# Per-block columns for the gated-delta output RMS statistics shared by ScalarE, GpSimd and VectorE

A Trainium2 kernel in raw Bass, reviewed for correctness before it was run.

## The reference

~~~python
import jax
import jax.numpy as jnp
from jax import lax
import numpy as np
D_MODEL = 1024
BATCH = 1
SEQ = 256
DEPTH = 2
CHUNK = 64
N_MIXERS = 2
RMS_EPS = 1e-6
SWA_WINDOW = 128
SWA_CHUNKS = SWA_WINDOW // CHUNK
A_HEADS = 16
A_KV_HEADS = 4
A_GROUP = A_HEADS // A_KV_HEADS
A_HEAD_DIM = 64
A_Q_DIM = A_HEADS * A_HEAD_DIM
A_KV_DIM = A_KV_HEADS * A_HEAD_DIM
A_QKV_DIM = A_Q_DIM + 2 * A_KV_DIM
B_QK_HEADS = 8
B_V_HEADS = 16
B_HEAD_DIM = 128
B_QK_DIM = B_QK_HEADS * B_HEAD_DIM
B_V_DIM = B_V_HEADS * B_HEAD_DIM
B_CONV_DIM = 2 * B_QK_DIM + B_V_DIM
B_IN_DIM = B_CONV_DIM + B_V_DIM + 2 * B_V_HEADS
CONV_WIDTH = 4
D_FF_DENSE = 2816
N_EXPERTS = 8
TOP_K = 2
D_FF_EXPERT = 3584
kernel_name = 'hybrid_swa_sink_gdn_moe_trunk'
def rmsnorm(x, g):
    xf = x.astype(jnp.float32)
    y = xf * lax.rsqrt(jnp.mean(xf * xf, axis=-1, keepdims=True) + RMS_EPS)
    return (y * g.astype(jnp.float32)).astype(x.dtype)
def l2norm(x):
    return x * lax.rsqrt(jnp.sum(x * x, axis=-1, keepdims=True) + RMS_EPS)
def alibi_slopes():
    return jnp.exp2(-8.0 * jnp.arange(1, A_HEADS + 1, dtype=jnp.float32) / A_HEADS)
def chunk_band(t, nc):
    pad = [(0, 0)] * t.ndim
    parts = []
    for back in range(SWA_CHUNKS - 1, -1, -1):
        pad[1] = (back, 0)
        parts.append(jnp.pad(t, pad)[:, :nc])
    return jnp.concatenate(parts, axis=2)
def swa_sink_attention(h, w_qkv, b_qkv, sinks, w_o):
    bsz, seq, _ = h.shape
    nc = seq // CHUNK
    kb_len = SWA_CHUNKS * CHUNK
    qkv = h @ w_qkv + b_qkv
    q, k, v = jnp.split(qkv, [A_Q_DIM, A_Q_DIM + A_KV_DIM], axis=-1)
    q = q.reshape(bsz, nc, CHUNK, A_KV_HEADS, A_GROUP, A_HEAD_DIM)
    k = k.reshape(bsz, nc, CHUNK, A_KV_HEADS, A_HEAD_DIM)
    v = v.reshape(bsz, nc, CHUNK, A_KV_HEADS, A_HEAD_DIM)
    k_band = chunk_band(k, nc)
    v_band = chunk_band(v, nc)
    scores = jnp.einsum('bnqhgd,bnkhd->bhgnqk', q, k_band).astype(jnp.float32) * (A_HEAD_DIM ** -0.5)
    qi = jnp.arange(CHUNK)[:, None]
    kj = jnp.arange(kb_len)[None, :]
    dist = jnp.abs(qi + (SWA_CHUNKS - 1) * CHUNK - kj).astype(jnp.float32)
    slopes = alibi_slopes().reshape(A_KV_HEADS, A_GROUP, 1, 1, 1)
    scores = scores - slopes * dist
    key_chunk = jnp.arange(nc)[:, None] + kj // CHUNK - (SWA_CHUNKS - 1)
    valid = (key_chunk >= 0)[:, None, :]
    scores = jnp.where(valid, scores, -jnp.inf)
    sink = sinks.astype(jnp.float32).reshape(A_KV_HEADS, A_GROUP, 1, 1, 1)
    m = jnp.maximum(jnp.max(scores, axis=-1, keepdims=True), sink)
    p = jnp.exp(scores - m)
    probs = p / (jnp.sum(p, axis=-1, keepdims=True) + jnp.exp(sink - m))
    out = jnp.einsum('bhgnqk,bnkhd->bnqhgd', probs.astype(v.dtype), v_band)
    return out.reshape(bsz, seq, A_Q_DIM) @ w_o
def causal_depthwise_conv(x, w):
    k_w, ch = w.shape
    return lax.conv_general_dilated(x, w[:, None, :], window_strides=(1,), padding=[(k_w - 1, 0)],
                                    dimension_numbers=('NWC', 'WIO', 'NWC'), feature_group_count=ch)
def chunk_gated_delta_rule(q, k, v, beta, g):
    bsz, seq, nh, dk = q.shape
    dv = v.shape[-1]
    nc = seq // CHUNK
    def to_chunks(t):
        return t.reshape(bsz, nc, CHUNK, nh, -1).transpose(0, 3, 1, 2, 4)
    q, k, v = to_chunks(q), to_chunks(k), to_chunks(v)
    beta = beta.reshape(bsz, nc, CHUNK, nh).transpose(0, 3, 1, 2)
    gc = jnp.cumsum(g.reshape(bsz, nc, CHUNK, nh).transpose(0, 3, 1, 2), axis=-1)
    causal = jnp.tril(jnp.ones((CHUNK, CHUNK), dtype=bool))
    strict = jnp.tril(jnp.ones((CHUNK, CHUNK), dtype=bool), k=-1)
    decay = jnp.exp(jnp.where(causal, gc[..., :, None] - gc[..., None, :], -jnp.inf))
    k_beta = k * beta[..., None]
    a_low = jnp.where(strict, jnp.einsum('bhnid,bhnjd->bhnij', k_beta, k) * decay, 0.0)
    eye = jnp.eye(CHUNK, dtype=q.dtype)
    t_inv = lax.linalg.triangular_solve(eye + a_low, jnp.broadcast_to(eye, a_low.shape),
                                        left_side=True, lower=True, unit_diagonal=True)
    u = t_inv @ (v * beta[..., None])
    w = t_inv @ (k_beta * jnp.exp(gc)[..., None])
    attn_intra = jnp.einsum('bhnid,bhnjd->bhnij', q, k) * decay
    q_dec = q * jnp.exp(gc)[..., None]
    g_last = gc[..., -1]
    k_tail = k * jnp.exp(g_last[..., None] - gc)[..., None]
    def step(state, inp):
        q_n, u_n, w_n, a_n, kt_n, gl_n = inp
        v_new = u_n - w_n @ state
        o_n = q_n @ state + a_n @ v_new
        state = state * jnp.exp(gl_n)[..., None, None] + jnp.swapaxes(kt_n, -1, -2) @ v_new
        return state, o_n
    xs = tuple(jnp.moveaxis(t, 2, 0) for t in (q_dec, u, w, attn_intra, k_tail, g_last))
    state0 = jnp.zeros((bsz, nh, dk, dv), dtype=q.dtype)
    _, o = lax.scan(step, state0, xs)
    return o.transpose(1, 0, 3, 2, 4).reshape(bsz, seq, nh, dv)
def gated_deltanet(h, w_in, conv_w, a_log, dt_bias, norm_g, w_o):
    bsz, seq, _ = h.shape
    proj = h @ w_in
    qkv, z, b, a = jnp.split(proj, [B_CONV_DIM, B_CONV_DIM + B_V_DIM, B_CONV_DIM + B_V_DIM + B_V_HEADS], axis=-1)
    qkv = jax.nn.silu(causal_depthwise_conv(qkv, conv_w)).astype(jnp.float32)
    q, k, v = jnp.split(qkv, [B_QK_DIM, 2 * B_QK_DIM], axis=-1)
    rep = B_V_HEADS // B_QK_HEADS
    q = jnp.repeat(l2norm(q.reshape(bsz, seq, B_QK_HEADS, B_HEAD_DIM)) * (B_HEAD_DIM ** -0.5), rep, axis=2)
    k = jnp.repeat(l2norm(k.reshape(bsz, seq, B_QK_HEADS, B_HEAD_DIM)), rep, axis=2)
    v = v.reshape(bsz, seq, B_V_HEADS, B_HEAD_DIM)
    beta = jax.nn.sigmoid(b.astype(jnp.float32))
    g = -jnp.exp(a_log.astype(jnp.float32)) * jax.nn.softplus(a.astype(jnp.float32) + dt_bias.astype(jnp.float32))
    o = chunk_gated_delta_rule(q, k, v, beta, g)
    o = o * lax.rsqrt(jnp.mean(o * o, axis=-1, keepdims=True) + RMS_EPS) * norm_g.astype(jnp.float32)
    o = o * jax.nn.silu(z.astype(jnp.float32).reshape(bsz, seq, B_V_HEADS, B_HEAD_DIM))
    return o.reshape(bsz, seq, B_V_DIM).astype(h.dtype) @ w_o
def swiglu(h, w_gate, w_up, w_down):
    return (jax.nn.silu(h @ w_gate) * (h @ w_up)) @ w_down
def moe_swiglu(h, w_router, w_gate, w_up, w_down):
    bsz, seq, dm = h.shape
    t = h.reshape(-1, dm)
    logits = (t @ w_router).astype(jnp.float32)
    top_v, top_i = lax.top_k(logits, TOP_K)
    gates = jax.nn.softmax(top_v, axis=-1)
    comb = jnp.sum(jax.nn.one_hot(top_i, N_EXPERTS, dtype=jnp.float32) * gates[..., None], axis=1)
    comb = comb.astype(t.dtype)
    out = jnp.zeros_like(t)
    for e in range(N_EXPERTS):
        out = out + comb[:, e:e + 1] * swiglu(t, w_gate[e], w_up[e], w_down[e])
    return out.reshape(bsz, seq, dm)
def setup_inputs(seed: int = 0) -> dict:
    key = jax.random.key(seed)
    ks = jax.random.split(key, 24)
    n_a = (DEPTH + 1) // 2
    n_b = DEPTH // 2
    f32 = jnp.float32
    def w(k, shape, fan_in):
        return jax.random.normal(k, shape, f32) * (fan_in ** -0.5)
    dt = jnp.exp(jax.random.uniform(ks[9], (n_b, B_V_HEADS), f32, np.log(1e-3), np.log(1e-1)))
    return {
        'x': jax.random.normal(ks[0], (BATCH, SEQ, D_MODEL), f32),
        'norm_g': 1.0 + 0.02 * jax.random.normal(ks[1], (DEPTH, 2, D_MODEL), f32),
        'final_norm_g': 1.0 + 0.02 * jax.random.normal(ks[2], (D_MODEL,), f32),
        'attn_w_qkv': w(ks[3], (n_a, D_MODEL, A_QKV_DIM), D_MODEL),
        'attn_b_qkv': 0.02 * jax.random.normal(ks[4], (n_a, A_QKV_DIM), f32),
        'attn_sinks': 0.5 * jax.random.normal(ks[5], (n_a, A_HEADS), f32),
        'attn_w_o': w(ks[6], (n_a, A_Q_DIM, D_MODEL), A_Q_DIM),
        'dn_w_in': w(ks[7], (n_b, D_MODEL, B_IN_DIM), D_MODEL),
        'dn_conv_w': w(ks[8], (n_b, CONV_WIDTH, B_CONV_DIM), CONV_WIDTH),
        'dn_a_log': jnp.log(jax.random.uniform(ks[10], (n_b, B_V_HEADS), f32, 1.0, 16.0)),
        'dn_dt_bias': dt + jnp.log(-jnp.expm1(-dt)),
        'dn_norm_g': 1.0 + 0.02 * jax.random.normal(ks[11], (n_b, B_HEAD_DIM), f32),
        'dn_w_o': w(ks[12], (n_b, B_V_DIM, D_MODEL), B_V_DIM),
        'ffn_w_gate': w(ks[13], (n_a, D_MODEL, D_FF_DENSE), D_MODEL),
        'ffn_w_up': w(ks[14], (n_a, D_MODEL, D_FF_DENSE), D_MODEL),
        'ffn_w_down': w(ks[15], (n_a, D_FF_DENSE, D_MODEL), D_FF_DENSE),
        'moe_w_router': w(ks[16], (n_b, D_MODEL, N_EXPERTS), D_MODEL),
        'moe_w_gate': w(ks[17], (n_b, N_EXPERTS, D_MODEL, D_FF_EXPERT), D_MODEL),
        'moe_w_up': w(ks[18], (n_b, N_EXPERTS, D_MODEL, D_FF_EXPERT), D_MODEL),
        'moe_w_down': w(ks[19], (n_b, N_EXPERTS, D_FF_EXPERT, D_MODEL), D_FF_EXPERT),
    }
def reference(x, norm_g, final_norm_g, attn_w_qkv, attn_b_qkv, attn_sinks, attn_w_o,
              dn_w_in, dn_conv_w, dn_a_log, dn_dt_bias, dn_norm_g, dn_w_o,
              ffn_w_gate, ffn_w_up, ffn_w_down,
              moe_w_router, moe_w_gate, moe_w_up, moe_w_down):
    for i in range(DEPTH):
        j = i // N_MIXERS
        h = rmsnorm(x, norm_g[i, 0])
        if i % N_MIXERS == 0:
            x = x + swa_sink_attention(h, attn_w_qkv[j], attn_b_qkv[j], attn_sinks[j], attn_w_o[j])
        else:
            x = x + gated_deltanet(h, dn_w_in[j], dn_conv_w[j], dn_a_log[j], dn_dt_bias[j], dn_norm_g[j], dn_w_o[j])
        h = rmsnorm(x, norm_g[i, 1])
        f = i // 2
        if i % 2 == 0:
            x = x + swiglu(h, ffn_w_gate[f], ffn_w_up[f], ffn_w_down[f])
        else:
            x = x + moe_swiglu(h, moe_w_router[f], moe_w_gate[f], moe_w_up[f], moe_w_down[f])
    return rmsnorm(x, final_norm_g)
_drawn_inputs = setup_inputs
def setup_inputs(seed=0):
    import zlib
    import numpy as np
    out = dict(_drawn_inputs(seed))
    spreads = {}
    factors = {}
    for name, (base, spread) in spreads.items():
        noise = np.random.default_rng([zlib.crc32(name.encode()), seed]).standard_normal(out[name].shape)
        drawn = base * np.exp(spread * noise) if base else spread * noise
        out[name] = jnp.asarray(drawn.astype(out[name].dtype))
    for name, factor in factors.items():
        out[name] = (out[name] * factor).astype(out[name].dtype)
    return out
~~~

## The kernel before

This version failed with a data race:

~~~text
RaceCondition: Single-core race (core 0)
WRITE(par_56) without proper synchronization with prior op READ(par_56) which is DVE instruction #262, but this WRITE is only synchronized with DVE instructions through #261.
Prior Instruction I-2324 : DVE TensorTensor wait:S[rs_ready]>=5 out=[dt.float32@otmp_94_set:[[512, 128], [1, 512]]] in=[dt.float32@bank0_set:[[512, 128], [1, 512]], dt.float32@par_56_set+692:[[964, 128], [1, 4], [0, 128]]] op=AluOpType.mult  update:S[dve_chain]++1
Current Instruction I-623 :  PL TensorTensor wait:S[mean_ready]>=6 out=[dt.float32@par_56_set+692:[[964, 128], [1, 4]]] in=[dt.float32@par_56_set+700:[[964, 128], [1, 4]], dt.float32@par_56_set+4:[[964, 128], [1, 4]]] op=AluOpType.pow  update:S[rs_ready]++1
~~~

Parts that the change does not touch are left out, as marked.

~~~python
from contextlib import ExitStack
import numpy as np
import concourse.bass as bass
from concourse import mybir
ALU = mybir.AluOpType
ACT = mybir.ActivationFunctionType
F32 = mybir.dt.float32
F32R = mybir.dt.float32r
I32 = mybir.dt.int32
U32 = mybir.dt.uint32
AX_X = mybir.AxisListType.X
P = 128
SEQ = 256
TB = SEQ // P
D = 1024
KT = D // P
EPS = 1e-6
CHUNK = 64
NCH = SEQ // CHUNK
HEADS, KV_HEADS, HD = 16, 4, 64
QKV = (HEADS + 2 * KV_HEADS) * HD
PAIRS = HEADS // 2
DFF = 2816
QK_DIM, V_DIM, BH = 1024, 2048, 128
LEVELS = 7
VH = 16
GROUPS = 4
GH = VH // GROUPS
IN_DIM = 2 * QK_DIM + 2 * V_DIM + 2 * VH
NE = 8
FFE = 3584
ECH = FFE // 512
BIG = 1e30
PANEL = 2048
RAW, SPLIT = 6, 3
TABLE = {}
# ... lines 37 to 62 left out
def trunk(nc, x, norm_g, final_norm_g, w_qkv, b_qkv, sinks, w_o, w_in, conv_w, a_log, dt_bias, dn_norm_g,
          dn_w_o, f_gate, f_up, f_down, w_router, e_gate, e_up, e_down, tab, ali, out):
    sems = {}
    psum = [nc.alloc_psum_tensor(f"bank{n}", [P, 512], F32) for n in range(8)]
    bank = [b[:, :] for b in psum]
    base = (nc.sbuf_base + 63) // 64 * 64
    KB = 1024
# ... lines 70 to 76 left out
    X = at("X", TB * D, 112)[:, :].rearrange("p (b d) -> p b d", b=TB)
    tabs = at("tabs", 13 * P, 120)
    par = at("par", 964, 128)
    S = at("S", GH * BH, 131.875)[:, :].rearrange("p (h d) -> p h d", h=GH)
# ... lines 81 to 105 left out
    A = eight("A", 56)
    dT, T = eight("dT", 60), eight("T", 60)
    dA, TT = eight("dA", 64), eight("TT", 64)
    gm, Pm = eight("gm", 68), eight("Pm", 68)
    vnew = at("vnew", GH * BH, W0 + 0)[:, :].rearrange("p (h d) -> p h d", h=GH)
    osq = at("osq", 512, W0 + 8)
    otmp = at("otmp", 512, W0 + 10)
# ... lines 113 to 137 left out
    g32, beta, gc, egc, ebeta, etail, sa, sb_ = (small(2 * VH) for _ in range(8))
    r8, ss8 = small(8), small(8)
    lg, top, oh1, oh2, tmp8, msk = (small(TB * NE) for _ in range(6))
    pos, cmb = (small(TB * (NE + 1)).rearrange("p (b e) -> p b e", b=TB) for _ in range(2))
# ... lines 142 to 145 left out
    npass = at("npass", 1, 131.8125, I32)
    ngain = at("ngain", BH, W0 + 72)
    cwrow = at("cwrow", P, 131.875)
    grow = at("grow", P, 132.875, parts=4 * KT)
# ... lines 150 to 152 left out
    with ExitStack() as ctx:
        def sem(name):
            if name not in sems:
                sems[name] = ctx.enter_context(nc.semaphore(name))
# ... lines 157 to 172 left out
        P_WO = len(panels)
        for c in range(4):
            rows(w_o, c * 256)
        P_FFN = len(panels)
        FCH = DFF // 256
# ... lines 178 to 183 left out
        P_IN = len(panels)
# ... lines 185 to 189 left out
        P_DNO = len(panels)
        for c in range(V_DIM // 256):
            rows(dn_w_o, c * 256)
        P_MOE = len(panels)
        EP = 6 * ECH
# ... lines 195 to 209 left out
        SPLIT_AFTER = (3, 4, 5, 6, 6, 7, 7)
# ... lines 211 to 219 left out
        def _(sp):
# ... lines 221 to 261 left out
            def down_panels(e, it, local, c):
                rows_ = e_down.rearrange("e r n -> (e r) n")
                for half in range(2):
                    src = rows_[bass.ds(e * FFE + (c * 512 + half * 256), 256), :].unsqueeze(0)
                    expert_panel(e, it, local + half, src.rearrange("a (k p) n -> p (a k) n", p=P))
            def head(e, it):
# ... lines 268 to 280 left out
                        chunk_panel(sp, it, c, 4 + i, e_down[bass.ds(e, 1), bass.ds(c * 512 + (i * 256 - 512), 256), :])
                down_panels(e, it, EP - 2, ECH - 1)
            head(0, 0)
            sp.wait_ge(sem("npass_ready"), 1)
            passes = sp.value_load(npass[0:1, 0:1], min_val=1, max_val=2)
            turns = passes * NE
            with sp.Fori(0, turns - 1) as it:
                e, following = sp.snap(it % NE), sp.snap((it + 1) % NE)
                body(e, it)
                head(following, it + 1)
            body(NE - 1, turns - 1)
            sp.wait_ge(sem("h_ready"), 1)
            sp.dma_start(gain3[:, :], final_norm_g.rearrange("(a d) -> a d", a=1).partition_broadcast(P)[:, 0]).then_inc(gain_loaded, 16)
            sp.wait_ge(sem("h_ready"), 2)
            sp.dma_start(out[0].rearrange("(b p) d -> p b d", p=P), H3).then_inc(sem("out_stored"), 16)
            sp.wait_ge(sem("out_stored"), 16)
        @block.gpsimd
        def _(pool):
            pool.memset(halfneg, -0.5).then_inc(sem("pool_const"), 1)
            pool.wait_ge(sem("pool_const"), 1)
            def rsqrt(dst, src, n, asked, count, scale):
                pool.wait_ge(sem(asked), count)
                pool.tensor_scalar(src, src, scale, EPS, ALU.mult, ALU.add).then_inc(sem("mean_ready"), 1)
                powers[0] += 1
                pool.wait_ge(sem("mean_ready"), powers[0])
                pool.tensor_tensor(dst, src, halfneg[:, 0:n], ALU.pow).then_inc(sem("rs_ready"), 1)
            powers = [0]
            def spread_g(g):
                for b in range(TB):
                    f_ = g32[:, b * VH + g * GH:b * VH + g * GH + GH].unsqueeze(2).broadcast_to([P, GH, P])
                    c_ = tb_("tri").unsqueeze(1).broadcast_to([P, GH, P])
                    i = pool.tensor_tensor(gm[:, 4 * b:4 * b + 4, :], c_, f_, ALU.mult)
                i.then_inc(sem("gm_ready"), 1)
            for m in range(3):
                rsqrt(rs, ms, 2, "ms_ready", m + 1, 1.0 / D)
            pool.wait_ge(sem("gate_dve"), 2)
            spread_g(0)
            for g in range(GROUPS):
                rsqrt(r8, ss8, 8, "sq_ready", 3 * g + 1, 1.0)
                pool.wait_ge(sem("qkn_ready"), g + 1)
                for src0, dst, fac in ((0, qdec, egc), (2, kbe, ebeta), (2, ktail, etail)):
                    for b in range(TB):
                        s_ = qk[:, 4 * b + src0:4 * b + src0 + 2, :].unsqueeze(2).broadcast_to([P, 2, 2, P])
                        f_ = fac[:, b * VH + g * GH:b * VH + g * GH + GH].rearrange("p (k r) -> p k r", r=2)
                        f_ = f_.unsqueeze(3).broadcast_to([P, 2, 2, P])
                        d_ = dst[:, 4 * b:4 * b + 4, :].rearrange("p (k r) f -> p k r f", r=2)
                        i = pool.tensor_tensor(d_, s_, f_, ALU.mult)
                    i.then_inc(sem("scaled"), 1)
                pool.wait_ge(sem("A_ready"), g + 1)
                for lv in range(1, LEVELS):
                    o = off0 if lv % 2 else off1
                    if lv >= 3:
                        pool.wait_ge(sem("P_psum"), (g * (LEVELS - 1) + lv - 2) * 2)
                    m_ = tb_(f"level{lv}").unsqueeze(1).broadcast_to([P, 8, P])
                    pool.tensor_tensor(o, A, m_, ALU.mult).then_inc(sem("off_ready"), 1)
                pool.wait_ge(sem("z_ready"), g + 1)
                for b in range(TB):
                    z_ = oall[:, b, g * 512:(g + 1) * 512].rearrange("p (h d) -> p h d", h=GH)
                    i = pool.tensor_tensor(z_, z_, ngain[:, :].unsqueeze(1).broadcast_to([P, GH, BH]), ALU.mult)
                i.then_inc(sem("zg_ready"), 1)
                if g + 1 < GROUPS:
                    pool.wait_ge(sem("dTT_psum"), 2 * (LEVELS - 1) * (g + 1))
                    spread_g(g + 1)
                for b in range(TB):
                    rsqrt(r8[:, 0:4], ss8[:, 0:4], 4, "sq_ready", 3 * g + 2 + b, 1.0 / BH)
            for m in range(2):
                rsqrt(rs, ms, 2, "ms_ready", 4 + m, 1.0 / D)
        @block.scalar
        def _(act):
            chain = [0]
            def link(i):
                chain[0] += 1
                i.then_inc(sem("act_chain"), 1)
                act.wait_ge(sem("act_chain"), chain[0])
            def hi(n, v):
                act.wait_ge(landed[n % RAW], 16 * (v // RAW + 1))
                if v >= SPLIT:
                    act.wait_ge(panel_used, v - SPLIT + 1)
                act.copy(slot(whi, n, SPLIT), slot(raw, n, RAW)).then_inc(hi_ready, 1)
            hi_panels = Split(hi)
            def split_hi(norm):
                for j in range(4):
                    act.wait_ge(sem("hT_psum"), 4 * norm + j + 1)
                    for k in range(2 * j, 2 * j + 2):
                        i = act.activation(xhi[:, k * SEQ:(k + 1) * SEQ], bank[j][:, k % 2 * SEQ:(k % 2 + 1) * SEQ],
                                           ACT.Copy, scale=gcol[:, norm * KT + k:norm * KT + k + 1])
                    i.then_inc(sem("xhi_ready"), 1)
                for b in range(TB):
                    i = act.activation(squares[:, b, :], X[:, b, :], ACT.Square, accum_out=ms[:, b:b + 1])
                i.then_inc(sem("ms_ready"), 1)
            act.wait_ge(sem("gcol_ready"), 1)
            act.wait_ge(x_loaded, 16)
            split_hi(0)
            hi_panels.upto(P_WO - 1)
            act.wait_ge(sem("qkv_ready"), 3)
            act.copy(vsh[HD:P, 0, :], qkv[0:HD, 0, QKV - 256:])
            act.copy(vsh[0:HD, 1, :], qkv[HD:P, 0, QKV - 256:])
            act.copy(vsh[HD:P, 1, :], qkv[0:HD, 1, QKV - 256:]).then_inc(sem("vsh_ready"), 1)
            for f in range(10):
                act.wait_ge(sem("head_psum"), f + 1)
                if f < 2:
                    src = bank[f % 4][0:HD, :].rearrange("p (h t) -> p h t", h=2)
                    dst = kT[:, 2 * f:2 * f + 2, CHUNK:]
                else:
                    src = bank[f % 4][0:HD, :].rearrange("p (h n q) -> p h n q", h=2, n=NCH)
                    dst = qT[:, :, 2 * f - 4:2 * f - 2, :].rearrange("p n h q -> p h n q")
                act.copy(dst, src).then_inc(sem("head_sb"), 1)
            hi_panels.upto(P_WO + 2)
            def exps(n):
                act.wait_ge(sem("max_ready"), n + 1)
                act.activation(es[n % 2], es[n % 2], ACT.Exp)
                for j in range(PAIRS):
                    s_ = sc[:, n % 2, j * P:(j + 1) * P]
                    i = act.activation(s_, s_, ACT.Exp, bias=nm[n % 2][:, j:j + 1], scale=1.0, accum_out=ssum[n % 2][:, j:j + 1])
                i.then_inc(sem("exp_ready"), 1)
            def probs_T(n):
                act.wait_ge(sem("pT_psum"), n + 1)
                if n:
                    act.wait_ge(sem("oT_psum"), n)
                for h in range(2):
                    i = act.copy(pT[:, 4 * h:4 * h + 4, :], bank[h].rearrange("p (j c) -> p j c", j=4))
                i.then_inc(sem("pT_ready"), 1)
            def attended_hi(n):
                act.wait_ge(sem("oT_psum"), n + 1)
                o_ = bank[2 + n % 2].rearrange("p (j t) -> p j t", j=PAIRS)
                act.copy(xhi[:, :].rearrange("p (j t) -> p j t", j=PAIRS)[:, :, n * CHUNK:(n + 1) * CHUNK], o_)\
                    .then_inc(sem("oThi_ready"), 1)
            exps(0)
            for n in range(NCH):
# ... lines 410 to 416 left out
            split_hi(1)
            act.wait_ge(sem("rs_ready"), 2)
            for c in range(FCH + 1):
                if c < FCH:
# ... lines 421 to 430 left out
            split_hi(2)
            act.wait_ge(sem("rs_ready"), 3)
            act.wait_ge(phase_b_params, 32)
            act.copy(hhi[:, 0:256], wba[:, :]).then_inc(sem("wba_hi"), 1)
# ... lines 435 to 464 left out
                hi_panels.upto(P_IN + 2 * part + 4)
                if part == 0:
                    gate_sums()
            for g in range(GROUPS):
                nxt = P_IN + 6 * (g + 1)
                more = g + 1 < GROUPS
                for t in range(8):
                    if t % 4 == 0:
                        act.wait_ge(sem("ch_psum"), 2 * g + t // 4 + 1)
                    act.activation(cvall[:, t, :], conv_src(t), ACT.Copy, scale=tap(g, t, 3)).then_inc(sem("tap_ready"), 1)
                projected(g, 2)
                hi_panels.upto(nxt + 2)
                act.wait_ge(sem("conv_ready"), 2 * g + 1)
                act.activation(cvall[:, 0:4, :], cvall[:, 0:4, :], ACT.Silu).then_inc(sem("convs_ready"), 1)
                act.wait_ge(sem("back_psum"), 2 * g + 1)
                for n in range(8):
                    i = act.activation(qkT[:, n, :], bank[4 + n // 4][:, n % 4 * P:(n % 4 + 1) * P], ACT.Square,
                                       accum_out=ss8[:, n:n + 1])
                i.then_inc(sem("sq_ready"), 1)
                for b in range(TB):
                    i = act.copy(qk[:, 4 * b:4 * b + 4, :], four(4 + b))
                i.then_inc(sem("qk_ready"), 1)
                act.wait_ge(sem("conv_ready"), 2 * g + 2)
                act.activation(cvall[:, 4:8, :], cvall[:, 4:8, :], ACT.Silu).then_inc(sem("convs_ready"), 1)
                if more:
                    projected(g + 1, 0)
                act.wait_ge(sem("dec_ready"), g + 1)
                act.activation(dA, dA, ACT.Exp, scale=-1.0)
                act.activation(dT, dT, ACT.Exp).then_inc(sem("decay_ready"), 1)
                act.wait_ge(sem("qkT_psum"), g + 1)
                for b in range(TB):
                    i = act.copy(qkT[:, 4 * b:4 * b + 4, :], four(b))
                i.then_inc(sem("qkT_ready"), 1)
                act.wait_ge(sem("qdT_psum"), g + 1)
                for b in range(TB):
                    i = act.copy(qdecT[:, 4 * b:4 * b + 4, :], four(4 + b))
                i.then_inc(sem("qdT_ready"), 1)
                for b in range(TB):
                    act.wait_ge(sem("TT0_psum"), 2 * g + b + 1)
                    act.copy(TT[:, 4 * b:4 * b + 4, :], four(b)).then_inc(sem("TT0_ready"), 1)
                if more:
                    hi_panels.upto(nxt + SPLIT_AFTER[0])
                for lv in range(1, LEVELS):
                    u = g * (LEVELS - 1) + lv - 1
                    for b in range(TB):
                        act.wait_ge(sem("P_psum"), 2 * u + b + 1)
                        act.copy(Pm[:, 4 * b:4 * b + 4, :], four(2 + b)).then_inc(sem("P_ready"), 1)
                    if lv < LEVELS - 1:
                        v_ = g * (LEVELS - 2) + lv - 1
                        for b in range(TB):
                            act.wait_ge(sem("T_psum"), 2 * v_ + b + 1)
                            act.copy(T[:, 4 * b:4 * b + 4, :], four(b)).then_inc(sem("T_ready"), 1)
                    if more:
                        if lv == 2:
                            projected(g + 1, 1)
                        hi_panels.upto(nxt + SPLIT_AFTER[lv])
                act.wait_ge(sem("wT_psum"), g + 1)
                for b in range(TB):
                    i = act.copy(wT[:, 4 * b:4 * b + 4, :], four(4 + b))
                i.then_inc(sem("wT_ready"), 1)
                for b in range(TB):
                    act.wait_ge(sem("v_psum"), g * TB + b + 1)
                    act.copy(vnew, bank[2].rearrange("p (h d) -> p h d", h=GH)).then_inc(sem("v_ready"), 1)
                    act.wait_ge(sem("o_psum"), g * TB + b + 1)
                    if b:
                        act.wait_ge(sem("rs_ready"), 3 + 3 * g + 2)
                    for h in range(GH):
                        i = act.activation(osq[:, h * P:(h + 1) * P], bank[b][:, h * P:(h + 1) * P], ACT.Square,
                                           accum_out=ss8[:, h:h + 1])
                    i.then_inc(sem("sq_ready"), 1)
                    if more:
                        hi_panels.upto(nxt + 7 + b)
            hi_panels.upto(P_DNO + 2)
            for f in range(8):
                act.wait_ge(sem("on_psum"), f + 1)
                if f >= 4:
                    act.wait_ge(panel_used, P_DNO + f - 4 + 1)
                act.copy(xhi[:, (f % 4) * 512:(f % 4 + 1) * 512], bank[f % 4]).then_inc(sem("onhi_ready"), 1)
                hi_panels.upto(P_DNO + f + 2)
            hi_panels.upto(P_MOE - 1)
            act.wait_ge(sem("h_ready"), 1)
            act.copy(h2hi, H3).then_inc(sem("h2hi_ready"), 1)
            for j in range(4):
                act.wait_ge(sem("hT_psum"), 13 + j)
                act.copy(hTf[:, 2 * j:2 * j + 2, :], bank[j].rearrange("p (k t) -> p k t", k=2)).then_inc(sem("hTf_ready"), 1)
            act.wait_ge(sem("route_dve"), 1)
            act.activation(e2[:, 0:2], e2[:, 0:2], ACT.Exp).then_inc(sem("route_act"), 1)
            act.wait_ge(sem("npass_ready"), 1)
            passes = act.value_load(npass[0:1, 0:1], min_val=1, max_val=2)
            def ehi(it, local, more=0):
                n = P_MOE + local
                act.wait_ge(landed[n % RAW], it * (16 * EP // RAW) + more * 16 + 16 * (n // RAW + 1))
                act.wait_ge(panel_used, it * EP + more * 6 + (n - SPLIT + 1))
                act.copy(slot(whi, n, SPLIT), slot(raw, n, RAW)).then_inc(hi_ready, 1)
            def silu(it, local, more=0):
                act.wait_ge(panel_used, it * EP + more * 6 + (P_MOE + local + 1))
                act.activation(sil[:, :], bank[0], ACT.Silu).then_inc(sem("esil_ready"), 1)
            def hidden_hi(u):
                act.wait_ge(sem("ehT_psum"), u + 1)
                act.copy(hhi[:, :], bank[2]).then_inc(sem("ehhi_ready"), 1)
            def gathered_hi(done):
                for h in range(2):
                    act.wait_ge(sem("gath_psum"), done + (h + 1))
                    act.copy(xhi[:, h * 512:(h + 1) * 512], bank[6 + h]).then_inc(sem("gxhi_ready"), 1)
            def output_hi(it):
                act.wait_ge(panel_used, it * EP + P_MOE)
                for h in range(2):
                    i = act.copy(yhi[:, h * 512:(h + 1) * 512], bank[3 + h])
                i.then_inc(sem("yhi_ready"), 1)
            act.wait_ge(sem("zeroed"), 1)
            gathered_hi(0)
            with act.Fori(0, passes) as q:
                with act.Fori(0, NE) as e:
                    it = q * NE + e
                    for i in range(3):
                        ehi(it, i)
                    output_hi(it)
                    for i in range(3, 6):
                        ehi(it, i)
                    silu(it, 3)
                    hidden_hi(it * ECH)
                    act.wait_ge(sem("selT_psum"), it + 1)
                    act.copy(selT[:, :], bank[6][:, 0:256]).then_inc(sem("selT_ready"), 1)
                    for i in range(6, 10):
                        ehi(it, i)
                    silu(it, 7)
                    ehi(it, 10)
                    ehi(it, 11)
                    hidden_hi(it * ECH + 1)
                    with act.Fori(2, ECH - 1) as c:
                        for i in range(12, 16):
                            ehi(it, i, c - 2)
                        silu(it, 13, c - 2)
# ... lines 598 to 609 left out
        def _(dve):
# ... lines 611 to 620 left out
            def norm(n, g_, h_):
# ... lines 622 to 625 left out
                i.then_inc(sem("ms_ready"), 1)
                dve.wait_ge(sem("rs_ready"), n + 1 + 3 * GROUPS)
                for b in range(TB):
                    i = dve.scalar_tensor_tensor(out=h_[:, b, :], in0=X[:, b, :], scalar=rs[:, b:b + 1], in1=g_,
# ... lines 630 to 659 left out
            for c in range(3):
                lo_panels.upto(min(2 * c + 3, P_WO - 1))
                dve.wait_ge(panel_used, 2 * c + 2)
                dve.wait_ge(sem("rs_ready"), 1)
                for b in range(TB):
                    i = dve.scalar_tensor_tensor(out=qkv[:, b, c * 512:(c + 1) * 512], in0=bank[4 + 2 * (c % 2) + b],
# ... lines 666 to 683 left out
            def normalised(n):
# ... lines 685 to 688 left out
                link(dve.reciprocal(rsum[m], ssum[m]))
                dve.tensor_tensor(s3, s3, rsum[m].unsqueeze(2).broadcast_to([P, PAIRS, P]), ALU.mult)\
                    .then_inc(sem("probs_ready"), 1)
            def attended_lo(n):
# ... lines 693 to 728 left out
            dve.wait_ge(sem("ba_psum"), 1)
            dve.wait_ge(sem("rs_ready"), 3)
            for b in range(TB):
                i = dve.tensor_scalar(ba[:, b * 32:(b + 1) * 32], bank[4][:, b * 32:(b + 1) * 32], rs[:, b:b + 1], None, ALU.mult)
# ... lines 733 to 736 left out
            two = lambda t: t.rearrange("p (b h) -> p b h", b=TB)
            twice = lambda t: t.unsqueeze(1).broadcast_to([P, TB, VH])
            dve.tensor_scalar(beta, beta, 1.0, None, ALU.add)
            link(dve.tensor_tensor(two(sa), a2, twice(dtb), ALU.add))
# ... lines 741 to 753 left out
            for g in range(GROUPS):
                nxt = P_IN + 6 * (g + 1)
                more = g + 1 < GROUPS
                for half in range(2):
                    for w in (2, 1, 0):
                        s_ = 3 - w
                        for t in range(4 * half, 4 * half + 4):
                            if w == 2:
                                dve.wait_ge(sem("tap_ready"), 8 * g + t // 2 * 2 + 2)
                            i = dve.scalar_tensor_tensor(out=cvall[:, t, s_:], in0=conv_src(t)[:, 0:SEQ - s_],
                                                         scalar=tap(g, t, w), in1=cvall[:, t, s_:], op0=ALU.mult, op1=ALU.add)
                        if w:
                            link(i)
                    i.then_inc(sem("conv_ready"), 1)
                lo_panels.upto(nxt + 2)
                dve.wait_ge(sem("R_psum"), g + 1)
                for n in range(8):
                    b, h = divmod(n, GH)
                    col = gc[:, b * VH + g * GH + h:b * VH + g * GH + h + 1]
                    r_ = bank[b][:, h * P:(h + 1) * P]
                    dve.scalar_tensor_tensor(out=dA[:, n, :], in0=r_, scalar=col, in1=tb_("off_strict"),
                                             op0=ALU.subtract, op1=ALU.add)
                    i = dve.scalar_tensor_tensor(out=dT[:, n, :], in0=r_, scalar=col, in1=tb_("off_upper"),
                                                 op0=ALU.subtract, op1=ALU.subtract)
                i.then_inc(sem("dec_ready"), 1)
                dve.wait_ge(sem("back_psum"), 2 * g + 2)
                for b in range(TB):
                    be = beta[:, b * VH + g * GH:b * VH + g * GH + GH].unsqueeze(2).broadcast_to([P, GH, P])
                    i = dve.tensor_tensor(vb[:, 4 * b:4 * b + 4, :], bank[2 + b].rearrange("p (n f) -> p n f", n=4), be, ALU.mult)
                i.then_inc(sem("vb_ready"), 1)
                dve.wait_ge(sem("qk_ready"), g + 1)
                dve.wait_ge(sem("rs_ready"), 3 + 3 * g + 1)
                r3 = r8.rearrange("p (b n) -> p b n", b=TB)
                link(dve.tensor_scalar(r3[:, :, 0:2], r3[:, :, 0:2], BH ** -0.5, None, ALU.mult))
                dve.tensor_tensor(qk, qk, r8.unsqueeze(2).broadcast_to([P, 8, P]), ALU.mult).then_inc(sem("qkn_ready"), 1)
                dve.wait_ge(sem("decay_ready"), g + 1)
                dve.wait_ge(sem("kk_psum"), g + 1)
                for n in range(8):
                    b, h = divmod(n, GH)
                    kk = bank[2 + b].rearrange("p (k m f) -> p k m f", k=2, m=2)[:, h // 2]
                    dve.scalar_tensor_tensor(out=A[:, n, :], in0=kk[:, 1, :], scalar=beta[:, b * VH + g * GH + h:b * VH + g * GH + h + 1],
                                             in1=dA[:, n, :], op0=ALU.mult, op1=ALU.mult)
                    i = dve.tensor_tensor(attnT[:, n, :], kk[:, 0, :], dT[:, n, :], ALU.mult)
                i.then_inc(sem("A_ready"), 1)
                dve.wait_ge(sem("A_ready"), g + 1)
                link(dve.tensor_tensor(T, A, tb_("level0").unsqueeze(1).broadcast_to([P, 8, P]), ALU.mult))
                dve.tensor_tensor(T, ident.unsqueeze(1).broadcast_to([P, 8, P]), T, ALU.subtract).then_inc(sem("T0_ready"), 1)
                if more:
                    lo_panels.upto(nxt + SPLIT_AFTER[0])
                for lv in range(1, LEVELS):
                    u = g * (LEVELS - 1) + lv - 1
                    for b in range(TB):
                        dve.wait_ge(sem("dTT_psum"), 2 * u + b + 1)
                        t_ = TT[:, 4 * b:4 * b + 4, :]
                        dve.tensor_tensor(t_, t_, bank[4 + b].rearrange("p (n f) -> p n f", n=4), ALU.subtract)\
                            .then_inc(sem("TT_ready"), 1)
                    if more:
                        lo_panels.upto(nxt + SPLIT_AFTER[lv])
                for b in range(TB):
                    if b == 0:
                        dve.wait_ge(sem("s_psum"), g + 1)
                        dve.tensor_copy(S, bank[3].rearrange("p (h d) -> p h d", h=GH)).then_inc(sem("S_ready"), 1)
                    dve.wait_ge(sem("rs_ready"), 3 + 3 * g + 2 + b)
                    o3 = otmp[:, :].rearrange("p (h d) -> p h d", h=GH)
                    link(dve.tensor_tensor(o3, bank[b].rearrange("p (h d) -> p h d", h=GH),
                                           r8[:, 0:4].unsqueeze(2).broadcast_to([P, GH, BH]), ALU.mult))
                    z_ = oall[:, b, g * 512:(g + 1) * 512]
                    dve.wait_ge(sem("zg_ready"), g + 1)
                    dve.tensor_tensor(z_, z_, otmp[:, :], ALU.mult).then_inc(sem("o_done"), 1)
                    if more:
                        lo_panels.upto(nxt + 7 + b)
            lo_panels.upto(P_DNO + 2)
            for f in range(8):
                dve.wait_ge(sem("onhi_ready"), f + 1)
                s_ = slice((f % 4) * 512, (f % 4 + 1) * 512)
                dve.tensor_tensor(xlo[:, s_], bank[f % 4], xhi[:, s_].bitcast(F32), ALU.subtract).then_inc(sem("onlo_ready"), 1)
                lo_panels.upto(P_DNO + f + 2)
            lo_panels.upto(P_MOE - 1)
            add_y(P_MOE)
            dve.wait_ge(sem("x_ready"), 6)
            norm(3, gain3[:, :], H3)
            dve.wait_ge(sem("h2hi_ready"), 1)
            dve.tensor_tensor(h2lo, H3, h2hi.bitcast(F32), ALU.subtract).then_inc(sem("h2lo_ready"), 1)
            dve.wait_ge(sem("logit_psum"), 1)
            link(dve.tensor_copy(lg, bank[4][:, 0:TB * NE]))
            topu = topi.bitcast(U32)
            for b in range(TB):
                i = dve.max(top[:, b * NE:(b + 1) * NE], lg[:, b * NE:(b + 1) * NE])
            link(i)
            for b in range(TB):
                i = dve.max_index(topu[:, b * NE:(b + 1) * NE], top[:, b * NE:(b + 1) * NE], lg[:, b * NE:(b + 1) * NE])
            link(i)
            link(dve.tensor_copy(tmp8, topu))
            t3 = top.rearrange("p (b e) -> p b e", b=TB)
            i3 = tmp8.rearrange("p (b e) -> p b e", b=TB)
            dve.tensor_tensor(e2[:, 0:2], t3[:, :, 1], t3[:, :, 0], ALU.subtract).then_inc(sem("route_dve"), 1)
            for b in range(TB):
                dve.tensor_scalar(oh1[:, b * NE:(b + 1) * NE], tb_("iota")[:, 0:NE], i3[:, b, 0:1], None, ALU.is_equal)
                i = dve.tensor_scalar(oh2[:, b * NE:(b + 1) * NE], tb_("iota")[:, 0:NE], i3[:, b, 1:2], None, ALU.is_equal)
            link(i)
            dve.tensor_tensor(msk, oh1, oh2, ALU.add).then_inc(sem("route_dve"), 1)
            dve.wait_ge(sem("route_act"), 1)
            link(dve.tensor_scalar(gt[:, 0:2], e2[:, 0:2], 1.0, None, ALU.add))
            link(dve.reciprocal(gt[:, 0:2], gt[:, 0:2]))
            link(dve.tensor_tensor(gt[:, 2:4], gt[:, 0:2], e2[:, 0:2], ALU.mult))
            for b in range(TB):
                s_ = slice(b * NE, (b + 1) * NE)
                i = dve.tensor_scalar(cmb[:, b, 1:], oh1[:, s_], gt[:, b:b + 1], None, ALU.mult)
            link(i)
            for b in range(TB):
                s_ = slice(b * NE, (b + 1) * NE)
                i = dve.scalar_tensor_tensor(out=cmb[:, b, 1:], in0=oh2[:, s_], scalar=gt[:, 2 + b:3 + b], in1=cmb[:, b, 1:],
                                             op0=ALU.mult, op1=ALU.add)
            link(i)
            dve.tensor_copy(cmb[:, :, 0:1], cmb[:, :, NE:])
            dve.wait_ge(sem("rank_psum"), 1)
            by_block = lambda t: t.rearrange("p (b e) -> p b e", b=TB)
            link(dve.tensor_tensor(pos[:, :, 0:NE], by_block(bank[5][:, 0:TB * NE]), by_block(msk), ALU.mult))
            link(dve.tensor_scalar(pos[:, :, 0:NE], pos[:, :, 0:NE], -1.0, None, ALU.add))
            dve.tensor_scalar(pos[:, :, NE:], pos[:, :, 0:1], -float(P), None, ALU.add)
            link(dve.tensor_reduce(cnt, bank[5][:, 16:16 + NE], AX_X, ALU.max))
            link(dve.tensor_scalar(cnt, cnt, float(P) + 0.5, 1.0, ALU.is_gt, ALU.add))
            link(dve.tensor_copy(npass[:, :], cnt))
            dve.tensor_copy(gt[:, 0:1], gt[:, 0:1]).then_inc(sem("npass_ready"), 1)
            dve.tensor_copy(gt[:, 1:2], gt[:, 1:2]).then_inc(sem("acc_added"), 1)
            dve.wait_ge(sem("npass_ready"), 1)
            passes = dve.value_load(npass[0:1, 0:1], min_val=1, max_val=2)
            def elo(it, local, more=0):
                n = P_MOE + local
                dve.wait_ge(hi_ready, it * EP + more * 6 + (n + 1))
# ... lines 884 to 964 left out
        def _(pe):
# ... lines 966 to 1134 left out
            for g in range(GROUPS):
# ... lines 1136 to 1182 left out
                for b in range(TB):
                    for h in range(GH):
                        i = pe.transpose(bank[b][:, h * P:(h + 1) * P], T[:, 4 * b + h, :], ident)
                    i.then_inc(sem("TT0_psum"), 1)
                pe.wait_ge(sem("qdT_ready"), g + 1)
                for lv in range(1, LEVELS):
# ... lines 1189 to 1191 left out
                    for b in range(TB):
                        if lv == 1:
                            pe.wait_ge(sem("TT0_ready"), 2 * g + b + 1)
                        else:
                            pe.wait_ge(sem("TT_ready"), 2 * (u - 1) + b + 1)
                        for h in range(GH):
                            i = pe.matmul(bank[2 + b][:, h * P:(h + 1) * P], o[:, 4 * b + h, :], TT[:, 4 * b + h, :],
                                          start=True, stop=True)
# ... lines 1200 to 1202 left out
                    for b in range(TB):
                        pe.wait_ge(sem("P_ready"), 2 * u + b + 1)
                        if lv > 1:
                            pe.wait_ge(sem("T_ready"), 2 * (g * (LEVELS - 2) + lv - 2) + b + 1)
                        for h in range(GH):
                            i = pe.matmul(bank[4 + b][:, h * P:(h + 1) * P], T[:, 4 * b + h, :], Pm[:, 4 * b + h, :],
                                          start=True, stop=True)
                        i.then_inc(sem("dTT_psum"), 1)
                    if lv < LEVELS - 1:
                        for b in range(TB):
                            pe.wait_ge(sem("TT_ready"), 2 * u + b + 1)
                            for h in range(GH):
                                i = pe.transpose(bank[b][:, h * P:(h + 1) * P], TT[:, 4 * b + h, :], ident)
                            i.then_inc(sem("T_psum"), 1)
# ... lines 1217 to 1222 left out
                for b in range(TB):
                    pe.wait_ge(*((sem("S_ready"), g + 1) if b else (sem("wT_ready"), g + 1)))
                    for h in range(GH):
                        o_ = bank[2][:, h * P:(h + 1) * P]
                        m = 4 * b + h
# ... lines 1228 to 1232 left out
                    if b == 0:
                        for h in range(GH):
                            i = pe.matmul(bank[3][:, h * P:(h + 1) * P], ktail[:, h, :], vnew[:, h, :], start=True, stop=True)
                        i.then_inc(sem("s_psum"), 1)
                    for h in range(GH):
                        o_ = bank[b][:, h * P:(h + 1) * P]
                        m = 4 * b + h
# ... lines 1240 to 1356 left out
_INS = ["x", "norm_g", "final_norm_g", "attn_w_qkv", "attn_b_qkv", "attn_sinks", "attn_w_o", "dn_w_in", "dn_conv_w",
        "dn_a_log", "dn_dt_bias", "dn_norm_g", "dn_w_o", "ffn_w_gate", "ffn_w_up", "ffn_w_down", "moe_w_router",
        "moe_w_gate", "moe_w_up", "moe_w_down"]
_SINGLE = ["attn_w_qkv", "attn_w_o", "dn_w_in", "dn_w_o", "ffn_w_gate", "ffn_w_up", "ffn_w_down",
           "moe_w_gate", "moe_w_up", "moe_w_down"]
def kernel(**inputs):
# ... lines 1363 to 1366 left out
    def given(name, a):
        arrays[name] = a
        return nc.dram_tensor(name, a.shape, mybir.dt.from_np(a.dtype), kind="ExternalInput").ap()
# ... lines 1370 to 1374 left out
    args.append(nc.dram_tensor("out_0_dram", (1, SEQ, D), F32, kind="ExternalOutput").ap())
# ... lines 1376 to 1379 left out
~~~

## The change

In each head group of the gated delta rule, ScalarE sums the squares of the outputs of both 128-token blocks, GpSimd turns the sums into reciprocal roots, and VectorE scales the outputs with them. The change gives block `b` its own four columns, `4*b` to `4*b+3`, in both `ss8` and `r8`, where both blocks used columns 0 to 3 before. GpSimd can then compute block 1 while VectorE still reads block 0. ScalarE no longer needs to wait for `rs_ready` before it squares block 1.

~~~diff
--- before.py
+++ after.py
@@ -341,9 +341,9 @@
                 if g + 1 < GROUPS:
                     pool.wait_ge(sem("dTT_psum"), 2 * (LEVELS - 1) * (g + 1))
                     spread_g(g + 1)
                 for b in range(TB):
-                    rsqrt(r8[:, 0:4], ss8[:, 0:4], 4, "sq_ready", 3 * g + 2 + b, 1.0 / BH)
+                    rsqrt(r8[:, 4 * b:4 * b + 4], ss8[:, 4 * b:4 * b + 4], 4, "sq_ready", 3 * g + 2 + b, 1.0 / BH)
             for m in range(2):
                 rsqrt(rs, ms, 2, "ms_ready", 4 + m, 1.0 / D)
         @block.scalar
         def _(act):
@@ -525,13 +525,11 @@
                 for b in range(TB):
                     act.wait_ge(sem("v_psum"), g * TB + b + 1)
                     act.copy(vnew, bank[2].rearrange("p (h d) -> p h d", h=GH)).then_inc(sem("v_ready"), 1)
                     act.wait_ge(sem("o_psum"), g * TB + b + 1)
-                    if b:
-                        act.wait_ge(sem("rs_ready"), 3 + 3 * g + 2)
                     for h in range(GH):
                         i = act.activation(osq[:, h * P:(h + 1) * P], bank[b][:, h * P:(h + 1) * P], ACT.Square,
-                                           accum_out=ss8[:, h:h + 1])
+                                           accum_out=ss8[:, 4 * b + h:4 * b + h + 1])
                     i.then_inc(sem("sq_ready"), 1)
                     if more:
                         hi_panels.upto(nxt + 7 + b)
             hi_panels.upto(P_DNO + 2)
@@ -815,9 +813,9 @@
                         dve.tensor_copy(S, bank[3].rearrange("p (h d) -> p h d", h=GH)).then_inc(sem("S_ready"), 1)
                     dve.wait_ge(sem("rs_ready"), 3 + 3 * g + 2 + b)
                     o3 = otmp[:, :].rearrange("p (h d) -> p h d", h=GH)
                     link(dve.tensor_tensor(o3, bank[b].rearrange("p (h d) -> p h d", h=GH),
-                                           r8[:, 0:4].unsqueeze(2).broadcast_to([P, GH, BH]), ALU.mult))
+                                           r8[:, 4 * b:4 * b + 4].unsqueeze(2).broadcast_to([P, GH, BH]), ALU.mult))
                     z_ = oall[:, b, g * 512:(g + 1) * 512]
                     dve.wait_ge(sem("zg_ready"), g + 1)
                     dve.tensor_tensor(z_, z_, otmp[:, :], ALU.mult).then_inc(sem("o_done"), 1)
                     if more:
~~~

## The check

The check is the build for the chip, then a run in the instruction-level simulator with its race detector on. The run must end, and the outputs must be finite and agree with the reference within bounds. The ways it can end:

A. it passes
B. a data race: two accesses to the same memory (SBUF, PSUM or DRAM) that nothing orders, a PSUM bank conflict among them
C. a semaphore race: a wait that different increments can meet, or an increment or clear that is not ordered with a wait and can change what the wait sees
D. deadlock or hang: instructions wait on each other for ever, whether the build finds the cycle, the simulator stops, or the run times out
E. NaN or inf turns up in an output or on the way
F. wrong values: finite, but they differ from the reference by more than the check allows
G. a read of memory that was never written or still holds another tile's data, or an access out of bounds
H. the build refuses the kernel: no space, an operand or instruction that the hardware rules do not allow, or a check of the builder such as low-precision accumulation
I. the chip stops the program with an error

## The review, before the run

**The reported race.** GpSimd's block-1 `pow` overwrote `r8[:, 0:4]` (par+692) while VectorE's block-0 multiply read it. Block 1 now writes par+696..699 and block 0 is read at par+692..695, so the two are disjoint. All three sites use the same index: ScalarE `ss8[:, 4 * b + h:...]`, GpSimd `4 * b:4 * b + 4` on both tensors, VectorE `r8[:, 4 * b:4 * b + 4]`. Both tensors are `small(8)`, so the largest index, 7, fits.

**`ss8`, removed wait.** ScalarE's block-1 sums go to columns 4..7 while GpSimd may still rewrite columns 0..3 in place. These are disjoint. The last earlier user of columns 4..7 is the q/k `rsqrt(r8, ss8, 8, ...)` of the same group. It raises `rs_ready` to 3+3g+1, VectorE waits for that before `qkn_ready`, and ScalarE is behind PE work on the normalised q/k (`qkT_psum`). Ordered.

**`r8[:, 4:8]` within a group.** VectorE's q/k multiply reads all eight columns and raises `qkn_ready`. GpSimd waits `qkn_ready` g+1 long before its block statistics. Ordered.

**Next group.** GpSimd rewrites all of `r8` after `sq_ready` 3(g+1)+1. ScalarE raises that only after `conv_ready` 2(g+1)+1. VectorE raises that after its block-1 multiply of group g in program order, and that multiply is also linked. So VectorE's read of `r8` precedes GpSimd's write. ScalarE's eight new sums into `ss8` follow the same `conv_ready`, and VectorE has by then waited `rs_ready` 3+3g+3, so GpSimd's last read of `ss8` is over.

**Counts.** `sq_ready` gets three increments per group, all from ScalarE, and GpSimd waits 3g+1, 3g+2, 3g+3. `rs_ready` comes only from GpSimd: 3, then 12, then 2. VectorE waits 3+3g+2+b, and `norm` waits n+1+12, so 16 and 17. ScalarE may now reach 3g+3 before GpSimd tests 3g+2. That is harmless with one incrementing engine and `>=` waits.

**`osq`.** Both blocks dump squares into the same 512 columns, and the removed wait used to order ScalarE with itself. Another path remains. The block-1 `vnew` copy follows the block-0 squares in program order and raises `v_ready`. PE needs `vnew` for the block-1 output before `o_psum`, and ScalarE waits `o_psum` g*TB+2. Nobody reads `osq`.

**Other edges the wait carried.** It put ScalarE behind GpSimd's `zg_ready` multiply and `spread_g(g+1)`. ScalarE next writes `Pm`, which shares space with `gm`, after `P_psum` of the next group. PE has read `gm` for `R_psum` by then. `qk` is rewritten only after `conv_ready`. `whi` is gated by `panel_used`.

**PSUM.** ScalarE may square `bank[1]` while VectorE reads `bank[0]`: different banks. VectorE reads `bank[b]` only after the statistic derived from ScalarE's finished read. `vnew` is overwritten after block 0's `o_psum`.

**Deadlock.** One wait is removed and none added, so no new cycle can arise.

**Numerics.** The scale 1/BH, `EPS` and power -0.5 are unchanged. The q/k values left in columns 4..7 are overwritten by `accum_out`, as columns 0..3 already were. Reading four new columns per block matches heads to columns.

**Least trust.** `otmp` is single. VectorE's block-1 multiply writes it after the block-0 `z_` multiply read it, with no link between. This is a write after a read on one in-order engine. The hazard the Trainium skill's VectorE page (DVE Perf Modes) documents is a read after a write, and `link` covers that here. The other remaining risk is that the earlier run stopped in group 0, so reuse across groups and everything later was not checked in that run, and parts of PE and `projected` are not shown.

Chances: A 0.80, B 0.10, C 0.01, D 0.02, E 0.01, F 0.03, G 0.01, H 0.01, I 0.01.

Forecast: A.

## The result

The version failed with a data race.

~~~text
RaceCondition: Single-core race (core 0)
WRITE(otmp_94) without proper synchronization with prior op READ(otmp_94) which is DVE instruction #263, but this WRITE is only synchronized with DVE instructions through #262.
Prior Instruction I-2323 : DVE TensorTensor wait:S[zg_ready]>=1 out=[dt.float32@oall_74_set:[[4096, 128], [1, 512]]] in=[dt.float32@oall_74_set:[[4096, 128], [1, 512]], dt.float32@otmp_94_set:[[512, 128], [1, 512]]] op=AluOpType.mult  update:S[o_done]++1
Current Instruction I-2325 : DVE TensorTensor wait:S[rs_ready]>=6 out=[dt.float32@otmp_94_set:[[512, 128], [1, 512]]] in=[dt.float32@bank1_set:[[512, 128], [1, 512]], dt.float32@par_56_set+696:[[964, 128], [1, 4], [0, 128]]] op=AluOpType.mult  update:S[dve_chain]++1
~~~

## The repair

A later version passed the same check. Against the failing version:

~~~diff
--- before.py
+++ after.py
@@ -103,19 +103,19 @@
     qk = eight("qk", 44)
     vb = eight("vb", 48)
     qkT, off1 = eight("qkT", 52), eight("off1", 52)
     A = eight("A", 56)
     dT, T = eight("dT", 60), eight("T", 60)
     dA, TT = eight("dA", 64), eight("TT", 64)
     gm, Pm = eight("gm", 68), eight("Pm", 68)
     vnew = at("vnew", GH * BH, W0 + 0)[:, :].rearrange("p (h d) -> p h d", h=GH)
     osq = at("osq", 512, W0 + 8)
-    otmp = at("otmp", 512, W0 + 10)
+    otmp = [at(f"otmp{b}", 512, W0 + kb) for b, kb in enumerate((10, 2))]
     h2hi = at("h2hi", TB * D, W0 + 0, F32R)[:, :].rearrange("p (b d) -> p b d", b=TB)
     h2lo = at("h2lo", TB * D, W0 + 8, F32R)[:, :].rearrange("p (b d) -> p b d", b=TB)
     sel = at("sel", TB * P, W0 + 20, F32R)[:, :].rearrange("p (b s) -> p b s", b=TB)
     selT = at("selT", TB * P, W0 + 21, F32R)
     yhi = at("yhi", D, W0 + 22, F32R)
     ylo = at("ylo", D, W0 + 26, F32R)
     hTf = at("hTf", KT * SEQ, W0 + 34)[:, :].rearrange("p (k t) -> p k t", k=KT)
     gain3 = at("gain3", D, W0 + 42)
     H3 = at("H3", TB * D, W0 + 46)[:, :].rearrange("p (b d) -> p b d", b=TB)
@@ -806,24 +806,24 @@
                         dve.tensor_tensor(t_, t_, bank[4 + b].rearrange("p (n f) -> p n f", n=4), ALU.subtract)\
                             .then_inc(sem("TT_ready"), 1)
                     if more:
                         lo_panels.upto(nxt + SPLIT_AFTER[lv])
                 for b in range(TB):
                     if b == 0:
                         dve.wait_ge(sem("s_psum"), g + 1)
                         dve.tensor_copy(S, bank[3].rearrange("p (h d) -> p h d", h=GH)).then_inc(sem("S_ready"), 1)
                     dve.wait_ge(sem("rs_ready"), 3 + 3 * g + 2 + b)
-                    o3 = otmp[:, :].rearrange("p (h d) -> p h d", h=GH)
+                    o3 = otmp[b][:, :].rearrange("p (h d) -> p h d", h=GH)
                     link(dve.tensor_tensor(o3, bank[b].rearrange("p (h d) -> p h d", h=GH),
                                            r8[:, 4 * b:4 * b + 4].unsqueeze(2).broadcast_to([P, GH, BH]), ALU.mult))
                     z_ = oall[:, b, g * 512:(g + 1) * 512]
                     dve.wait_ge(sem("zg_ready"), g + 1)
-                    dve.tensor_tensor(z_, z_, otmp[:, :], ALU.mult).then_inc(sem("o_done"), 1)
+                    dve.tensor_tensor(z_, z_, otmp[b][:, :], ALU.mult).then_inc(sem("o_done"), 1)
                     if more:
                         lo_panels.upto(nxt + 7 + b)
             lo_panels.upto(P_DNO + 2)
             for f in range(8):
                 dve.wait_ge(sem("onhi_ready"), f + 1)
                 s_ = slice((f % 4) * 512, (f % 4 + 1) * 512)
                 dve.tensor_tensor(xlo[:, s_], bank[f % 4], xhi[:, s_].bitcast(F32), ALU.subtract).then_inc(sem("onlo_ready"), 1)
                 lo_panels.upto(P_DNO + f + 2)
             lo_panels.upto(P_MOE - 1)
~~~

## Which parts matter

Each of these was run through the same check:

- only the part of the repair at lines 815 to 815 (from `o3 = otmp[:, :].rearrange("p (h d) -> p h d", h=GH)`) of the failing version: was refused by the build ("IndexError: too many indices for AP: access pattern is 1-dimensional, but 2 were indexed /   line 1374, in kernel: trunk(nc, *args) /   line 607, in trunk: @block.vector")
- only the part of the repair at lines 820 to 820 (from `dve.tensor_tensor(z_, z_, otmp[:, :], ALU.mult).then_inc(sem("o_done")`) of the failing version: was refused by the build ("IndexError: too many indices for AP: access pattern is 1-dimensional, but 2 were indexed /   line 1374, in kernel: trunk(nc, *args) /   line 607, in trunk: @block.vector")
- the repair without its part at lines 112 to 112 (from `otmp = at("otmp", 512, W0 + 10)`) of the failing version: was refused by the build ("IndexError: too many indices for AP: access pattern is 1-dimensional, but 2 were indexed /   line 1374, in kernel: trunk(nc, *args) /   line 607, in trunk: @block.vector")

## Why

**The fault.** `otmp` is one buffer of 512 fp32 columns used by both blocks: `otmp = at("otmp", 512, W0 + 10)`. Block 0 fills it with a linked multiply. It then reads it in `dve.tensor_tensor(z_, z_, otmp[:, :], ALU.mult).then_inc(sem("o_done"), 1)`. Block 1 refills the same bytes. The `z_` multiply raises only `o_done`, and VectorE waits for nothing that its completion raises before block 1 writes.

**Which trip.** The current instruction waits `rs_ready>=6`. The wait is `3 + 3 * g + 2 + b`, so g = 0 and b = 1. The prior instruction waits `zg_ready>=1`, so g = 0, and reads `oall` at offset 0, so b = 0.

**The order of events, in VectorE's own count.**
1. The block-0 multiply into `otmp` is linked, so VectorE has waited for it. The earlier report numbers this instruction #262.
2. The block-0 `z_` multiply, #263, reads `otmp`. VectorE does not wait for it before step 3.
3. The block-1 multiply writes `otmp` after `rs_ready>=6`.

The wait in step 3 cannot bring #263 along. The earlier report says GpSimd's `pow` for block 1, the instruction that raises `rs_ready` to 6, was synchronised with VectorE only through #261. VectorE's own `link` brings #262. The maximum is #262, which is the number in the failing message, and the read is #263.

**Relation to the change.** The new column indices in `ss8` and `r8` are not the cause, and the run got past the earlier `par` report. The wait that ScalarE lost is not the cause either. It waited for `rs_ready` 5, which GpSimd raises before #262 can start, so it could not have carried #263. The same `otmp` lines stood in the version before. The hazard was therefore already present there, and the `par` report ended that run first. This follows from the two messages; that version with only the `par` race removed and the ScalarE wait kept was not run.

**The repair.** `otmp` becomes a list of two buffers, one per block, at W0 + 10 and W0 + 2. The block-1 write no longer touches the bytes that #263 reads, so this removes the conflict and does not merely quiet the check.

Reuse in the next group is covered by existing links. The block-1 multiply is linked and follows #263, and the detector counts VectorE instructions "through" a number, so `otmp[0]` is free by then. The linked convolution steps of the next group do the same for `otmp[1]`. The second buffer starts where `vnew` ends: 512 fp32 from W0 + 0 is 2 KiB. Other tenants of W0 + 2 stand in lines left out, but the later version passed.

**What the part runs decide.** Each of the three was refused with the same IndexError, because `otmp` was still a single tensor and `otmp[b][:, :]` indexes it as a list. They show that the two indexing edits, alone or together, do not build without the list. The list without both of them was not run; from the code, `otmp[:, :]` on a Python list would be refused too. They say nothing more about the race.

A smaller alternative is to keep one buffer and put `dve.wait_ge(sem("o_done"), TB * g + b)` before the multiply into it. It assumes that nothing else raises `o_done`. Not run.

**Not settled.** The lines of `lo_panels` are left out. The message shows only that whatever it issued between the two blocks did not order #263.

## On a chip

Nothing shown measures harm from a same-engine write after read. The Trainium skill's VectorE page (DVE Perf Modes) measures stale data for a read after a write without a semaphore, and says that an instruction that is not held starts before the earlier one has drained. From the code, both instructions walk the 512 columns in the same order with the reader first, so harm looks unlikely; that is inference, not run.

## The review in hindsight

The review found the exact place and then excused it. Under least trust it says of `otmp`: "This is a write after a read on one in-order engine. The hazard the Trainium skill's VectorE page (DVE Perf Modes) documents is a read after a write, and `link` covers that here." The unchecked assumption was that the race detector objects only to hazards measured on the chip. The check includes the detector, and it asks for a synchronised completion.

The review had already applied the stricter rule elsewhere. For `osq` it noted that the wait "used to order ScalarE with itself" and searched for another path until it found one through `v_ready` and `o_psum`. The same search for `otmp` finds none: the `z_` multiply raises only `o_done`, and VectorE never waits for it there.

The numbers were in the first report. `rs_ready` 6 carries VectorE through #261 and the link carries #262, while the `z_` multiply is the next one. The review also noted that the earlier run stopped in group 0, but it did not connect that with the `otmp` read one VectorE instruction further on.

The analysis of `ss8` and `r8` agrees with both later runs. B was given 0.10.

## What to carry to other kernels

When a repair removes one reported race, go on to the next few instructions on the same engines: a run stops at the first report, and a second conflict can stand right behind it. For a scratch buffer reused per block, find the wait that covers its last reader before the next write, even when both are on one engine, because the detector here counts completions that were waited for and not program order alone. A link on the producer covers the read after it, not the next overwrite.
